# A change to a kernel

A Trainium2 kernel in Tile. Each change is traced through the code before it is run; then its result is given, and at the end why.

## The inputs

From the reference program:

~~~python
D_MODEL = 1024
BATCH = 1
SEQ = 512
DEPTH = 1
GRID_W = 64
CTX_LEN = 256
D_MIX = D_MODEL
GLA_WIDTH = D_MIX // 2
POOL_WIDTH = D_MIX - GLA_WIDTH
GLA_HEADS = 4
GLA_DV = GLA_WIDTH // GLA_HEADS
GLA_DK = GLA_DV // 2
GLA_QK = GLA_HEADS * GLA_DK
GATE_RANK = 16
GATE_NORMALIZER = 16.0
GLA_CHUNK = 64
POOL_GROUPS = 4
POOL_GC = POOL_WIDTH // POOL_GROUPS
POOL_WINDOWS = (2, 4, 8, 16)
N_EXPERTS = 32
TOP_K = 4
D_FF = D_MODEL
SWIGLU_LIMIT = 7.0
SWIGLU_ALPHA = 1.702
EXPERT_BLOCK = 128
N_MOD = 6
EPS = 1e-6
D_IN = 2 * GLA_QK + 2 * GLA_WIDTH + 2 * GATE_RANK + POOL_WIDTH
SPLIT_POINTS = (GLA_QK, 2 * GLA_QK, 2 * GLA_QK + GLA_WIDTH, 2 * GLA_QK + 2 * GLA_WIDTH,
                2 * GLA_QK + 2 * GLA_WIDTH + GATE_RANK, 2 * GLA_QK + 2 * GLA_WIDTH + 2 * GATE_RANK)
DEPTH_2 = 2
MIX_WIDTH = 2 * D_MODEL
FOURIER_WIDTH = MIX_WIDTH // 2
N_FOURIER_GROUPS = 4
FOURIER_GROUP = FOURIER_WIDTH // N_FOURIER_GROUPS
ATTN_WIDTH = MIX_WIDTH - FOURIER_WIDTH
HEAD_DIM = 128
def setup_inputs(seed=0):
    out = dict(first_inputs(seed))
    for name, value in second_inputs(seed + 1).items():
        if name != "x":
            out[name + "_2"] = value
    return out
def setup_inputs(seed=0):
    import zlib
    import numpy as np
    out = dict(_drawn_inputs(seed))
    spreads = {}
    factors = {'norm_mix_w': 4.42,
     'norm_mlp_w': 2.998,
     'gla_norm_w': 7.949,
     'b_router': 4.036,
     'b_gu': 8.0,
     'b_down': 8.0,
     'even_norm_2': 6.114,
     'q_gain_2': 8.0,
     'k_gain_2': 8.0,
     'odd_norm_2': 13.984,
     'gate_a_b_2': 64.0,
     'gate_x_b_2': 62.292,
     'final_norm_2': 7.999,
     'conv_b_2': 6.208}
    for name, (base, spread) in spreads.items():
        noise = np.random.default_rng([zlib.crc32(name.encode()), seed]).standard_normal(out[name].shape)
        drawn = base * np.exp(spread * noise) if base else spread * noise
        out[name] = __import__('jax').numpy.asarray(drawn.astype(out[name].dtype))
    for name, factor in factors.items():
        out[name] = (out[name] * factor).astype(out[name].dtype)
    return out
~~~

## The kernel

This version passes the check below. Parts that the changes do not touch are left out, as marked.

~~~python
from contextlib import ExitStack
import numpy as np
import concourse.bass as bass
import concourse.tile as tile
from concourse import mybir
from concourse._compat import with_exitstack
F32 = mybir.dt.float32
F32R = mybir.dt.float32r
BF = mybir.dt.bfloat16
I32 = mybir.dt.int32
U8 = mybir.dt.uint8
AF = mybir.ActivationFunctionType
OP = mybir.AluOpType
# ... lines 14 to 16 left out
D = 1024
T = 512
NT = 4
KT = 8
EPS = 1e-6
WINDOWS = (2, 4, 8, 16)
NE = 32
# ... lines 24 to 26 left out
SLOTS = 96
# ... lines 28 to 34 left out
def constants():
# ... lines 36 to 68 left out
    for n, w in enumerate(WINDOWS):
        lo = w // 2
        hi = w - 1 - lo
# ... lines 72 to 90 left out
def bcast(ap, n, off=0, parts=128):
    return bass.AP(tensor=ap.tensor, offset=ap.offset + off, ap=[[0, parts], [1, n]])
class Ctx:
    pass
def setup(ctx, tc, I, C, S):
    nc = S.nc = tc.nc
    S.tc, S.I, S.C = tc, I, C
    S.const = ctx.enter_context(tc.tile_pool(name="const", bufs=1, reuse_waits="tile"))
    S.dram = ctx.enter_context(tc.tile_pool(name="scratch", bufs=1, space=DRAM))
    k = S.const.tile([128, K_COLS], F32, name="cst_k")
    nc.sync.dma_start(k, C["cst_k"])
    S.k = k
    S.ident = k[:, K_ID:K_ID + 128]
    S.h2d = S.dram.tile([T, D], F32, name="h2d")
    S.ydr = S.dram.tile([T + SLOTS, D], F32, name="ydr")
    S.mhalf = S.const.tile([128, 8], F32, name="mhalf")
    nc.gpsimd.memset(S.mhalf, -0.5)
    S.vt1 = S.const.tile([128, 128], F32, name="vt1")
# ... lines 109 to 114 left out
    S.act_prev = r.ins
    return r
def split(S, hi, lo, src):
    if S.any:
        S.nc.any.tensor_copy(hi, src)
    else:
        S.nc.scalar.copy(hi, src)
    S.nc.vector.tensor_tensor(lo, src, hi.bitcast(F32), op=OP.subtract)
def mm3(S, ps, lh, ll, rh, rl, start, stop):
    mm = S.nc.tensor.matmul
    mm(ps, lh, rh, start=start, stop=False)
    mm(ps, lh, rl, start=False, stop=False)
    mm(ps, ll, rh, start=False, stop=stop)
class Weights:
    def __init__(self, S, ctx, words, raw, name, order=None):
        self.S, self.words, self.raw = S, words, raw
# ... lines 131 to 135 left out
    def open_parts(self, ctx, parts, name, order=None):
        self.parts, self.m, self.more = parts, 0, None
# ... lines 138 to 141 left out
    def pair(self):
        m = self.m % (self.parts + (self.more is not None))
        self.m += 1
        if m == self.parts:
            return [self.more.tile([128, self.words], F32R, name=n, tag="more" + n) for n in ("whi", "wlo")]
# ... lines 147 to 149 left out
        S = self.S
# ... lines 151 to 164 left out
    def get(self, view, shape):
        S = self.S
        rv = self.early.pop(0) if self.early else self.load(view, shape)
        n = int(np.prod(shape[1:]))
        hi, lo = self.pair()
# ... lines 170 to 181 left out
def phase_a(S):
    nc, tc, I, C = S.nc, S.tc, S.I, S.C
    x, cx = I["x"][0], I["ctx"][0]
    w_ada, w_in = I["w_ada"][0], I["w_in"][0]
    mm = nc.tensor.matmul
    pool = lambda c, name: c.enter_context(tc.tile_pool(name=name, bufs=1, reuse_waits="tile"))
    psum = lambda c, name: c.enter_context(tc.tile_pool(name=name, bufs=1, space=PSUM, reuse_waits="tile"))
    with ExitStack() as ax:
        W = Weights(S, ax, 1024, 4, "a_w")
# ... lines 191 to 200 left out
        adr = S.adr = S.dram.tile([4, D], F32, name="adr")
# ... lines 202 to 230 left out
        def token_major(n, c0, kn, p, tiles, src, ahead=False):
# ... lines 232 to 244 left out
            for k0 in range(0, KT, kn):
                wh, wl = nxt
# ... lines 247 to 280 left out
            bank = lambda name: ps.tile([128, 512], F32, name=name, tag="bank", bufs=8)
# ... lines 282 to 412 left out
        bank = lambda name: ps.tile([128, 512], F32, name=name, tag="g", bufs=4)
# ... lines 414 to 421 left out
        def pools():
            pp.extend(fbank(f"pp{m}") for m in range(4))
            for k0 in (0, 2, 4, 6):
                wh, wl = W.get(cols(1568, 512, k0, 2), [128, 2, 512])
# ... lines 426 to 477 left out
        def decays(i):
            tk = slice(i * 128, (i + 1) * 128)
# ... lines 480 to 508 left out
        def scores(i, E):
            for d in range(2):
                p = bank("pA")
                rows = slice(d * 64, (d + 1) * 64)
                for h in range(4):
                    mm(p[:, h * 128:(h + 1) * 128], E[rows, 1, h, :], E[rows, 0, h, :], start=True, stop=True)
                nc.vector.copy_predicated(Z[:, d], msk[:, d, None, :].to_broadcast([128, 4, 128]),
# ... lines 516 to 522 left out
        for m in range(4):
            act(S, gs[:, m], gs[:, m], AF.Silu)
            nc.vector.tensor_tensor(gs[:, m], gs[:, m], gnw[:, None, :].to_broadcast([128, 4, 128]), op=OP.mult)
        with ExitStack() as a1:
# ... lines 527 to 531 left out
            split(S, wp[:, 0], wp[:, 1], r)
            St = big.tile([128, 8, 4, 128], F32, name="St", tag="xTl")
            prev = None
            for s in range(11):
# ... lines 536 to 539 left out
                for h in range(4):
                    for d, (ti, half) in ((0, cf), (1, cb)):
                        r = slice(half * 64, half * 64 + 64)
                        mm(p[d * 64:(d + 1) * 64, h * 128:(h + 1) * 128], kdec[r, ti, h, d, :],
                           v[r, ti, h * 128:(h + 1) * 128], start=True, stop=True)
                cur = late.tile([128, 4, 128], F32, name="stt", tag="stt", bufs=2)
                if prev is None:
# ... lines 547 to 552 left out
                if s >= 3:
                    nc.scalar.copy(St[0:64, s - 3], cur[0:64])
                    nc.scalar.copy(St[64:128, 10 - s], cur[64:128])
# ... lines 556 to 561 left out
        attend_out(S, ax, fin, big, late, mt, W, bank, fbank, adr, acol, wp, A, v, Q2, St, gs, mTp)
def windows(S, pl, g, pp, mTp):
    nc, C = S.nc, S.C
    def ranges(steps, n):
        need = [(8, 8 + n)]
        for a, b in reversed(steps[1:]):
            lo, hi = need[0]
            need.insert(0, (lo - a, hi + b))
# ... lines 570 to 576 left out
    nc.scalar.copy(P0[:, :, 8:72], pp.rearrange("p (r c) -> p r c", r=8))
    V = pl.tile([128, 16, 64], F32, name="V0", tag="V", bufs=2)
    if g < 3:
        eng.memset(V[:, 0:4, :], 0.0)
        eng.memset(V[:, 12:16, :], 0.0)
    cur = P0
    for l, ((a, b), (lo, hi)) in enumerate(zip(steps, ranges(steps, 64))):
        if l == lv - 1:
            eng.tensor_tensor(V[:, 4:12, :], cur[:, :, lo - a:hi - a], cur[:, :, lo + b:hi + b], op=OP.add)
        else:
            n = pl.tile([128, 8, 80], F32, name="Ph", tag="Ph", bufs=2)
            eng.tensor_tensor(n[:, :, lo:hi], cur[:, :, lo - a:hi - a], cur[:, :, lo + b:hi + b], op=OP.add)
            cur = n
    if g < 3:
        for (a, b), (lo, hi) in zip(steps, ranges(steps, 8)):
            n = pl.tile([128, 16, 64], F32, name="Pv", tag="V", bufs=2)
            lo, hi = lo - 4, hi - 4
            eng.tensor_tensor(n[:, lo:hi, :], V[:, lo - a:hi - a, :], V[:, lo + b:hi + b, :], op=OP.add)
            V = n
        tot = V[:, 4:12, :]
    else:
        for n in (4, 2, 1):
            eng.tensor_tensor(V[:, 4:4 + n, :], V[:, 4:4 + n, :], V[:, 4 + n:4 + 2 * n, :], op=OP.add)
        tot = V[:, 4:5, :].to_broadcast([128, 8, 64])
    m = pl.tile([128, 8, 64], F32, name="mean", tag="mean", bufs=1)
    nc.scalar.dma_start(m.rearrange("p r c -> p (r c)"), bcast(C["cst_rc"], T, off=g * T))
    eng.tensor_tensor(m, tot, m, op=OP.mult)
    eng.tensor_tensor(m, m, P0[:, :, 8:72], op=OP.subtract)
    split(S, mTp[:, 0, g, :], mTp[:, 1, g, :], m.rearrange("p r c -> p (r c)"))
def pool_out(S, wp, bank, g, mTp):
# ... lines 607 to 611 left out
    nc.vector.scalar_tensor_tensor(mTp[:, 1, g, :], p, sc, mTp[:, 0, g, :].bitcast(F32), op0=OP.mult, op1=OP.subtract)
def attend_out(S, ax, fin, big, late, mt, W, bank, fbank, adr, acol, wp, A, v, Q2, St, gs, mTp):
    nc, tc, I = S.nc, S.tc, S.I
    mm = nc.tensor.matmul
# ... lines 616 to 620 left out
    nc.gpsimd.dma_start(g1b, bcast(adr, D, off=0))
    br = fin.tile([128, NE], F32, name="br")
    last = nc.gpsimd.dma_start(br, bcast(I["b_router"], NE))
    with tc.issue_after(last.ins):
        nc.gpsimd.dma_start(S.ydr[T:, :], x[0:SLOTS])
# ... lines 626 to 630 left out
    V = S.V
    for c, val in ((1, None), (2, 1.0)):
        for i in range(NT):
            nc.gpsimd.memset(V[:, i, :, c], 128.0 * i if val is None else val)
    nc.gpsimd.tensor_copy(V[:, :, :, 0], S.k[:, K_P:K_P + 1, None].to_broadcast([128, NT, NE]))
# ... lines 636 to 641 left out
    swr = big.tile([128, 2 * D + KT * NE], F32, name="sw", tag="qk")
    sw = swr[:, 0:2 * D].rearrange("p (a d) -> p a d", a=2)
    wr = swr[:, 2 * D:].rearrange("p (k e) -> p k e", k=KT)
    mTg = mt.tile([128, 2, 4, T], F32R, name="mTg", tag="xTh")
    on = {}
    def attended(i):
        p = bank("po")
        for h in range(4):
            e = slice(h * 128, (h + 1) * 128)
            mm(p[:, e], A[:, i, h, :], v[:, i, e], start=True, stop=False, skip_group_check=True)
            for c in range(2):
                cc = 2 * i + c
                tk = slice(cc * 64, cc * 64 + 64)
                mm(p[c * 64:c * 64 + 64, e], Q2[:, h, tk], St[:, cc, h, :], start=False, stop=True,
# ... lines 656 to 665 left out
    def turned(i):
        p2 = bank("pot")
        for h in range(4):
            nc.tensor.transpose(p2[:, h * 128:(h + 1) * 128], on[i][:, h, :], S.ident)
        tk = slice(i * 128, (i + 1) * 128)
        split(S, mTg[:, 0, :, tk], mTg[:, 1, :, tk], p2.rearrange("p (h t) -> p h t", h=4))
# ... lines 672 to 674 left out
    for h in range(2):
        cells = [fbank("pw") for _ in range(NT)]
        for k0 in (0, 2):
            wh, wl = nxt
# ... lines 679 to 684 left out
            for k in range(2):
                kk = k0 + k
                for i in range(NT):
                    tk = slice(i * 128, (i + 1) * 128)
                    mm3(S, cells[i], mTp[:, 0, kk, tk], mTp[:, 1, kk, tk], wh[:, k, :], wl[:, k, :], kk == 0, kk == 3)
# ... lines 690 to 694 left out
        for i in range(NT):
            add(i, slice(h * 512, (h + 1) * 512), cells[i])
# ... lines 697 to 699 left out
    for h in range(2):
        for k0 in (0, 2):
            r = W.load(wout(k0, h), [128, 2, 512])
            split(S, wo[h][0][:, k0:k0 + 2, :], wo[h][1][:, k0:k0 + 2, :], r)
    nc.gpsimd.dma_start(wr, I["w_router"][0].rearrange("(k p) e -> p k e", p=128))
    p = bank("pbr")
    for k in range(KT):
        mm(p[:, :NE], acol[:, 8 + k:9 + k].to_broadcast([128, 128]), wr[:, k, :], start=k == 0, stop=k == KT - 1)
    nc.vector.tensor_tensor(br, p[:, :NE], br, op=OP.add)
    nc.vector.tensor_tensor(wr, wr, acol[:, 16:24, None].to_broadcast([128, KT, NE]), op=OP.mult)
    plg, hT, ss, h2 = {}, {}, {}, {}
    def projected(i, h):
        tk = slice(i * 128, (i + 1) * 128)
        p = fbank("pw2")
        for k in range(4):
            mm3(S, p, mTg[:, 0, k, tk], mTg[:, 1, k, tk], wo[h][0][:, k, :], wo[h][1][:, k, :], k == 0, k == 3)
        c = slice(h * 512, (h + 1) * 512)
# ... lines 717 to 727 left out
    def scored(i, h):
        if h == 0:
            hT[i] = late.tile([128, KT, 128], F32, name="hT", tag=("Z", "Q2")[i % 2])
            plg[i] = bank("plg")
        p = bank("pht")
        for k in range(4):
            nc.tensor.transpose(p[:, k * 128:(k + 1) * 128], x1[:, i, (h * 4 + k) * 128:(h * 4 + k + 1) * 128], S.ident)
        nc.scalar.copy(hT[i][:, h * 4:h * 4 + 4, :], p.rearrange("p (k t) -> p k t", k=4))
        for k in range(h * 4, h * 4 + 4):
            mm(plg[i][:, :NE], hT[i][:, k, :], wr[:, k, :], start=k == 0, stop=k == KT - 1)
    def routed(i):
        tk = slice(i * 128, (i + 1) * 128)
# ... lines 740 to 743 left out
        nc.vector.scalar_tensor_tensor(lg, plg[i][:, :NE], rs, br, op0=OP.mult, op1=OP.add)
        nc.vector.scalar_tensor_tensor(h2[i], h2[i], rs, sw[:, 0], op0=OP.mult, op1=OP.add)
        S.h2d_last = nc.gpsimd.dma_start(S.h2d[tk, :], h2[i]).ins
        nc.gpsimd.dma_start(S.ydr[tk, :], x1[:, i, :])
        if S.dbg:
            nc.sync.dma_start(S.dbg["logits"][tk, :], lg)
            nc.sync.dma_start(S.dbg["h2"][tk, :], h2[i])
# ... lines 751 to 759 left out
    def weighted(i, lg, m8, nm, e4):
        nc.vector.tensor_scalar(nm[:, 0:1], m8[:, 0:1], -1.0, None, op0=OP.mult)
        act(S, e4, m8[:, 0:4], AF.Exp, bias=nm[:, 0:1], accum_out=nm[:, 1:2])
        wd = fin.tile([128, NE], F32, name="wd", tag="wd", bufs=1)
        act(S, wd, lg, AF.Exp, bias=nm[:, 0:1])
        nc.vector.reciprocal(nm[:, 2:3], nm[:, 1:2])
        nc.vector.scalar_tensor_tensor(wd, wd, nm[:, 2:3], maskb[:, i, :], op0=OP.mult, op1=OP.mult)
        for c in range(3):
            nc.vector.tensor_copy(V[:, i, :, 3 + c], wd)
            if c < 2:
                nc.vector.tensor_tensor(wd, wd, V[:, i, :, 3 + c], op=OP.subtract)
    def placed(i):
        p = bank("ppos")
        for j in range(i + 1):
            mm(p[:, :NE], ltb if j == i else onesb, maskb[:, j, :], start=j == 0, stop=j == i)
# ... lines 775 to 777 left out
    for n, dst in ((1, sw[:, 0]), (2, sw[:, 1])):
        nc.gpsimd.dma_start(dst, bcast(adr, D, off=n * D))
    nmw = late.tile([128, D], F32, name="nmw", tag="E")
    nc.scalar.dma_start(nmw, bcast(I["norm_mlp_w"], D))
# ... lines 782 to 797 left out
    for i in range(NT):
        mm(p[:SLOTS, 0:2], oh0[:, i], V[:, i, 0, 0:2], start=i == 0, stop=i == NT - 1)
    t = late.tile([SLOTS, 2], F32, name="tk0", tag="ss4", bufs=2)
    nc.vector.tensor_copy(t, p[:SLOTS, 0:2])
    S.first = nc.vector.tensor_tensor(S.gi0, t[:, 0:1], t[:, 1:2], op=OP.add).ins
    weighted(NT - 1, *last)
    p = bank("pcnt")
    for j in range(NT):
        mm(p[:, :NE], onesb, maskb[:, j, :], start=j == 0, stop=j == NT - 1)
    nc.vector.tensor_copy(S.cnt, p[:, :NE])
def tables(S, pl, bank, b):
    nc = S.nc
    es = slice(b * 4, b * 4 + 4)
    oh = pl.tile([128, NT, 4, SLOTS], BF, name="oh", tag="oh", bufs=1)
    iota = S.k[:, None, K_IOTA:K_IOTA + SLOTS].to_broadcast([128, 4, SLOTS])
    for i in range(NT):
        nc.vector.tensor_tensor(oh[:, i], iota, S.pos[:, i, es, None].to_broadcast([128, 4, SLOTS]), op=OP.is_equal)
    p = bank("ptab")
    for e in range(4):
        for i in range(NT):
            nc.tensor.matmul(p[:SLOTS, e * 6:e * 6 + 6], oh[:, i, e, :], S.V[:, i, b * 4 + e, :], start=i == 0, stop=i == NT - 1)
    sl = pl.tile([SLOTS, 4, 6], F32, name="sl", tag="sl", bufs=2)
    nc.vector.tensor_copy(sl, p[:SLOTS, 0:24].rearrange("p (e c) -> p e c", e=4))
    t = pl.tile([SLOTS, 4, 4], F32, name="tsl", tag="tsl", bufs=2)
    tok, sct = t[:, :, 0], t[:, :, 1]
    nc.vector.tensor_tensor(tok, sl[:, :, 0], sl[:, :, 1], op=OP.add)
    nc.vector.tensor_copy(S.gi[:, es], tok)
    nc.vector.scalar_tensor_tensor(sct, sl[:, :, 2], S.k[:SLOTS, K_NSLOT:K_NSLOT + 1], tok, op0=OP.mult, op1=OP.add)
    nc.vector.tensor_scalar(S.si[:, es], sct, S.k[:SLOTS, K_SLOT:K_SLOT + 1], None, op0=OP.add)
    nc.vector.tensor_tensor(sct, sl[:, :, 3], sl[:, :, 4], op=OP.add)
    nc.vector.tensor_tensor(S.wt[:, es], sct, sl[:, :, 5], op=OP.add)
# ... lines 829 to 842 left out
    S.over = n, x, j1
def overflow(S, pl, ps, bank, W):
    nc, tc, I = S.nc, S.tc, S.I
    mm = nc.tensor.matmul
    n, x, j1 = S.over
    ow = [t.bitcast(F32) for t in W.pair()]
    with tc.If(n > 0), tc.For_i(0, n):
# ... lines 850 to 862 left out
        nc.sync.dma_start(pe[:, :, None], S.pos[:, :, bass.ds(e, 1)])
        nc.sync.dma_start(ve[:, :, None, :], S.V[:, :, bass.ds(e, 1), :])
        nc.vector.tensor_tensor(be, j1, r[:, 1:2], op=OP.subtract)
        nc.vector.tensor_scalar(be, be, float(SLOTS), None, op0=OP.mult)
        nc.vector.tensor_scalar(pe, pe, be, None, op0=OP.subtract)
        oh = pl.tile([128, NT, 4, SLOTS], BF, name="oh", tag="oh", bufs=1)
        iota = S.k[:, None, K_IOTA:K_IOTA + SLOTS].to_broadcast([128, NT, SLOTS])
        nc.vector.tensor_tensor(oh[:, 0], iota, pe[:, :, None].to_broadcast([128, NT, SLOTS]), op=OP.is_equal)
        p = bank("optab")
        for i in range(NT):
            mm(p[:SLOTS, 0:6], oh[:, 0, i, :], ve[:, i, :], start=i == 0, stop=i == NT - 1)
        sl = pl.tile([SLOTS, 10], F32, name="osl")
        oi = pl.tile([SLOTS, 2], I32, name="ooi")
        nc.vector.tensor_copy(sl[:, 0:6], p[:SLOTS, 0:6])
        nc.vector.tensor_tensor(sl[:, 6:7], sl[:, 0:1], sl[:, 1:2], op=OP.add)
        nc.vector.tensor_copy(oi[:, 0:1], sl[:, 6:7])
        nc.vector.scalar_tensor_tensor(sl[:, 7:8], sl[:, 2:3], S.k[:SLOTS, K_NSLOT:K_NSLOT + 1], sl[:, 6:7],
                                       op0=OP.mult, op1=OP.add)
        nc.vector.tensor_scalar(oi[:, 1:2], sl[:, 7:8], S.k[:SLOTS, K_SLOT:K_SLOT + 1], None, op0=OP.add)
        nc.vector.tensor_tensor(sl[:, 8:9], sl[:, 3:4], sl[:, 4:5], op=OP.add)
        nc.vector.tensor_tensor(sl[:, 9:10], sl[:, 8:9], sl[:, 5:6], op=OP.add)
        xo = pl.tile([SLOTS, D], F32, name="xg", tag="xg", bufs=2)
        nc.gpsimd.indirect_dma_start(out=xo, out_offset=None, in_=S.h2d,
                                     in_offset=bass.IndirectOffsetOnAxis(ap=oi[:, 0:1], axis=0))
        def turned(src, tag):
            t = pl.tile([128, KT, SLOTS], F32, name="o" + tag, tag=tag, bufs=2)
            for h in range(2):
                p = bank("ot")
                for k in range(4):
                    kk = h * 4 + k
                    nc.tensor.transpose(p[:, k * SLOTS:(k + 1) * SLOTS], src[:, kk * 128:(kk + 1) * 128], S.ident[:SLOTS, :SLOTS])
                nc.scalar.copy(t[:, h * 4:h * 4 + 4, :], p[:, :4 * SLOTS].rearrange("p (k t) -> p k t", k=4))
            return t
        def weights(view, n, k):
            w = ow[k % 2][:, :n]
            nc.sync.dma_start(w, view.rearrange("o p c -> (o p) c"))
            return w
        def bias(view, n):
            b = pl.tile([SLOTS, D], F32, name="ob", tag="y", bufs=2)
            nc.sync.dma_start(b, view.to_broadcast([SLOTS, D]))
            return b
        xt = turned(xo, "xTh")
        p = ps.tile([SLOTS, 2048], F32, name="opgu", tag="gu", bufs=1)
        for k in range(KT):
            w = weights(I["w_gu"][0, bass.ds(e, 1), k * 128:(k + 1) * 128, :], 2048, k)
            for c in range(4):
                mm(p[:, c * 512:(c + 1) * 512], xt[:, k, :], w[:, c * 512:(c + 1) * 512], start=k == 0, stop=k == KT - 1)
        g = pl.tile([SLOTS, D], F32, name="g", tag="g", bufs=1)
        u = pl.tile([SLOTS, D], F32, name="u", tag="u", bufs=1)
        nc.vector.tensor_tensor(g, p[:, 0:D], bias(I["b_gu"][0, bass.ds(e, 1), 0:D], 0), op=OP.add)
        nc.vector.tensor_tensor(u, p[:, D:2 * D], bias(I["b_gu"][0, bass.ds(e, 1), D:2 * D], 1), op=OP.add)
        nc.vector.tensor_scalar(g, g, 7.0, None, op0=OP.min)
        nc.scalar.activation(g, g, AF.Silu, scale=ALPHA)
        nc.vector.tensor_scalar(u, u, 7.0, -7.0, op0=OP.min, op1=OP.max)
        nc.vector.scalar_tensor_tensor(u, u, 1.0, g, op0=OP.add, op1=OP.mult)
        nc.vector.tensor_scalar(u, u, 1.0 / ALPHA, None, op0=OP.mult)
        at = turned(u, "xTl")
        p = ps.tile([SLOTS, D], F32, name="opd", tag="dn", bufs=1)
        for k in range(KT):
# ... lines 922 to 929 stand in the diff
    nc, tc, I = S.nc, S.tc, S.I
# ... lines 931 to 938 stand in the diff
        ps = bx.enter_context(tc.tile_pool(name="b_ps", bufs=1, space=PSUM, reuse_waits="tile"))
        def bank(name):
            return ps.tile([128, 512], F32, name=name, tag="tr", bufs=2)
# ... lines 942 to 948 stand in the diff
            gi = S.gi[:, e:e + 1] if gi is None else gi
            S.gathered = nc.gpsimd.indirect_dma_start(out=xg[e], out_offset=None, in_=S.h2d,
                                         in_offset=bass.IndirectOffsetOnAxis(ap=gi, axis=0)).ins
        def turn(src, dst, e, name, bufs, scale=1.0):
            dst[e] = [pl.tile([128, KT, SLOTS], F32R, name=name + n, tag=name + n, bufs=bufs) for n in "hl"]
            for h in range(2):
                p = bank("p" + name)
                for k in range(4):
                    kk = h * 4 + k
                    nc.tensor.transpose(p[:, k * SLOTS:(k + 1) * SLOTS], src[:, kk * 128:(kk + 1) * 128], S.ident[:SLOTS, :SLOTS])
                hi, lo = [t[:, h * 4:h * 4 + 4, :] for t in dst[e]]
                p = p[:, :4 * SLOTS].rearrange("p (k t) -> p k t", k=4)
                if scale == 1.0:
                    split(S, hi, lo, p)
# ... lines 963 to 971 stand in the diff
                for h in (32, 96):
                    nc.vector.tensor_tensor(bt[h:h + 32], br[h:h + 32], bt[h:h + 32].bitcast(F32), op=OP.subtract)
        def gate_up(e, between):
            p = ps.tile([SLOTS, 2048], F32, name="pgu", tag="gu", bufs=1)
            xh, xl = xT.pop(e)
            for k in range(KT):
                if k in between:
                    between[k]()
                wh, wl = held.pop(0) if held else W.get(I["w_gu"][0, e, k * 128:(k + 1) * 128, :], [128, 2048])
                for a, w in ((xh, wh), (xh, wl), (xl, wh)):
                    for c in range(4):
# ... lines 983 to 989 stand in the diff
            u = pl.tile([SLOTS, D], F32, name="u", tag="u", bufs=1)
            nc.vector.tensor_scalar(g, p[:, 0:D], 7.0, None, op0=OP.min)
            nc.scalar.activation(g, g, AF.Silu, scale=ALPHA)
            nc.vector.tensor_scalar(u, p[:, D:2 * D], 7.0, -7.0, op0=OP.min, op1=OP.max)
            nc.vector.scalar_tensor_tensor(u, u, 1.0, g, op0=OP.add, op1=OP.mult)
# ... lines 995 to 1002 stand in the diff
                               [128, 2, D])
                for k in range(2):
# ... lines 1005 to 1013 stand in the diff
        ahead = [I["w_gu"][0, e, k * 128:(k + 1) * 128, :] for e in range(2) for k in range(KT)]
# ... lines 1015 to 1031 stand in the diff
        held = [W.get(I["w_gu"][0, 0, k * 128:(k + 1) * 128, :], [128, 2048]) for k in range(HN)]
# ... lines 1033 to 1043 stand in the diff
                ac[e] = swiglu(e, p)
                if e == 6:
                    vectors(S, pl, bank)
                if e + 2 < NE:
                    gather(e + 2)
            if e > 0:
                down(e - 1)
            if e < NE:
                turn(ac.pop(e), aT, e, "aT", 1, 1.0 / ALPHA)
def turned(S, pl, bank, xT, i, xn):
    nc = S.nc
    tk = slice(i * 128, (i + 1) * 128)
    for h in range(2):
        p = bank("pxn")
        for k in range(4):
            c = slice((h * 4 + k) * 128, (h * 4 + k + 1) * 128)
            nc.tensor.transpose(p[:, k * 128:(k + 1) * 128], xn[:, c], S.ident)
        split(S, xT[0][:, h * 4:h * 4 + 4, tk], xT[1][:, h * 4:h * 4 + 4, tk], p.rearrange("p (k t) -> p k t", k=4))
def project_tm(S, W, bank, w, xT, c0, n=512):
    p = [bank("pjt") for _ in range(NT)]
    kn = 1024 // n
    for k0 in range(0, KT, kn):
        wh, wl = W.get(w[k0 * 128:(k0 + kn) * 128, c0:c0 + n].rearrange("(k p) c -> p k c", p=128), [128, kn, n])
        for k in range(kn):
            kk = k0 + k
            for m in range(NT):
                c = slice(m * 128, (m + 1) * 128)
                mm3(S, p[m][:, :n], xT[0][:, kk, c], xT[1][:, kk, c], wh[:, k, :], wl[:, k, :], kk == 0, kk == KT - 1)
    return p
def project_fm(S, W, bank, w, xT, c0, nt=1, between=lambda: None):
    p = [bank("pjf") for _ in range(2)]
    ks = []
    for k0 in range(0, KT, 4):
        ks.append(W.get(w[k0 * 128:(k0 + 4) * 128, c0:c0 + 256].rearrange("(k p) c -> p k c", p=128), [128, 4, 256]))
    for t in range(nt):
        tk = slice(t * T // nt, (t + 1) * T // nt)
        if t == 1:
            between()
        for kk in range(KT):
            wh, wl = ks[kk // 4]
            for m in range(2):
                c = slice(m * 128, (m + 1) * 128)
                mm3(S, p[m][:, tk], wh[:, kk % 4, c], wl[:, kk % 4, c], xT[0][:, kk, tk], xT[1][:, kk, tk],
                    kk == 0, kk == KT - 1)
    return p
def mixed(S, pl, bufs, src):
    sh = pl.tile([128, T], F32R, name="sh", tag="sh", bufs=bufs)
    sl = pl.tile([128, T], F32R, name="sl", tag="sl", bufs=bufs)
    split(S, sh, sl, src)
    return sh, sl
class OutProj:
    def __init__(self, S, W, banks, w, src, cells, first, last):
        self.S, self.W, self.w, self.src = S, W, w, src
        self.p = banks and dict(zip(cells, banks))
        self.cells, self.first, self.last = cells, first, last
    def go(self, k, wh, wl, sh, sl, c):
        i, h = c
        tk, cs = slice(i * 128, (i + 1) * 128), slice(h * 512, (h + 1) * 512)
        mm3(self.S, self.p[c], sh[:, tk], sl[:, tk], wh[:, cs], wl[:, cs], k == self.first, k == self.last)
    def parts(self, pl, k, tags, bufs):
        sh, sl = [pl.tile([128, T], F32R, name="s" + n, tag=t, bufs=bufs) for n, t in zip("hl", tags)]
        split(self.S, sh, sl, self.src[:, k, :])
        return sh, sl
    def run(self, pl, ks, tags=("sh", "sl"), bufs=3):
        for k in ks:
            wh, wl = self.W.get(self.w[k * 128:(k + 1) * 128, :], [128, D])
            sh, sl = self.parts(pl, k, tags, bufs)
            for c in self.cells:
                self.go(k, wh, wl, sh, sl, c)
    def by_cell(self, pl, ks, done=lambda c: None):
        held = []
        for k in ks:
            r = self.W.load(self.w[k * 128:(k + 1) * 128, :], [128, D])
            wh, wl = [pl.tile([128, D], F32R, name="wk" + n, tag="wk" + n, bufs=len(ks)) for n in "hl"]
            split(self.S, wh, wl, r)
            held.append((k, wh, wl, *self.parts(pl, k, ("kh", "kl"), len(ks))))
# ... lines 1120 to 1124 left out
    nc, I = S.nc, S.I
# ... lines 1126 to 1133 left out
def vectors(S, pl, bank):
# ... lines 1135 to 1139 left out
    for src, dst, n in ((r2, S.v2, 112), (r3, S.v3, 80)):
        p = bank("pvt")
        nc.tensor.transpose(p[:, :n], src, S.ident[:n, :n])
# ... lines 1143 to 1161 left out
    nc.vector.tensor_scalar(S.spp, s, 8.0, None, op0=OP.mult)
def spectra_loads(S, W, fpl):
    nc, I, C = S.nc, S.I, S.C
# ... lines 1165 to 1172 left out
def spectra(S, W, ws, bank, tmp, fw):
    nc = S.nc
    dc = W.get(None, [128, 2, 512])
    S.gd = S.dram.tile([4, 256, 512], F32, name="gd")
    out = []
    for g in range(4):
        if g % 2 == 0:
            wc = [ws[:, g * 2 + n:g * 2 + n + 2] for n in (0, 2)]
            split(S, *wc, fw[g // 2])
            wc = [t.rearrange("p g (k c) -> p g k c", k=2) for t in wc]
        o = tmp[:, g * 2:g * 2 + 2, :]
        for m in range(2):
            p = bank("pG")
            for cs in range(2):
                for k in range(2):
                    c = slice(cs * 256 + m * 128, cs * 256 + (m + 1) * 128)
                    mm3(S, p[:, cs * 256:(cs + 1) * 256], dc[0][:, k, c], dc[1][:, k, c], wc[0][:, g % 2, k, :],
                        wc[1][:, g % 2, k, :], k == 0, k == 1)
            nc.scalar.copy(o[:, m, :], p)
        out.append(o)
    return out
def fourier(S, W, bank, bank2, fin, ds, mix, gates):
    nc, tc, I, C = S.nc, S.tc, S.I, S.C
    with ExitStack() as fx:
        pl = fx.enter_context(tc.tile_pool(name="f_pool", bufs=1, reuse_waits="tile"))
        for m in range(8 - 2 * len(gates)):
            act(S, mix[:, m, :], mix[:, m, :], AF.Silu)
        def channels(g):
            fi = [pl.tile([128, 2, T], F32R, name="fi" + n, tag="fi" + n, bufs=2) for n in "hl"]
            split(S, fi[0], fi[1], fin[:, g * 2:g * 2 + 2, :])
            Gh, Gl = W.get(S.gd[g].rearrange("(k p) c -> p k c", p=128), [128, 2, 512])
            Y = [pl.tile([128, 2, 2, 256], F32R, name="Y" + n, tag="Y" + n, bufs=2) for n in "hl"]
            for cs in range(2):
                p = bank("pY")
                c = slice(cs * 256, cs * 256 + 256)
                for i in range(2):
                    tk = slice(cs * 256 + i * 128, cs * 256 + i * 128 + 128)
                    for k in range(2):
                        mm3(S, p[:, i * 256:(i + 1) * 256], fi[0][:, k, tk], fi[1][:, k, tk], Gh[:, k, c], Gl[:, k, c],
                            k == 0, k == 1)
                split(S, Y[0][:, cs], Y[1][:, cs], p.rearrange("p (i c) -> p i c", i=2))
            p = bank("pyt")
            for m in range(2):
                c = slice(m * 128, (m + 1) * 128)
# ... lines 1217 to 1224 left out
        def positions(g, Y, yt):
            for m in range(2):
                pe, po = bank2("pEv"), bank2("pOd")
                c = slice(m * 128, (m + 1) * 128)
                for p, cs, dcs in ((pe, 0, slice(0, 258)), (po, 1, slice(258, 514))):
                    for k in range(2):
                        nn = dcs.stop - dcs.start
                        mm3(S, p[:, :nn], Y[0][:, cs, k, c], Y[1][:, cs, k, c], ds[0][:, k, dcs], ds[1][:, k, dcs],
                            k == 0, k == 1)
                ev = pl.tile([128, 258], F32, name="ev", tag="ev", bufs=2)
                for a in range(2):
                    act(S, ev[:, a::2], pe[:, a:258:2], AF.Identity, bias=yt[:, m, a:a + 1])
# ... lines 1237 to 1239 left out
                nc.vector.tensor_tensor(fm[:, 257:512], ev[:, 255:0:-1], po[:, 255:0:-1], op=OP.subtract)
# ... lines 1241 to 1249 left out
def rotary_loads(S, tpl, pl):
    nc, I, C = S.nc, S.I, S.C
    tabs = []
    for n, gname in enumerate(("q_gain_2", "k_gain_2")):
# ... lines 1254 to 1256 left out
        nc.sync.dma_start(gb.rearrange("p a b c -> p (a b c)"), bcast(I[gname], 128))
# ... lines 1258 to 1267 left out
def attention(S, W, bank, bank2, w, xT, pk, mix, fin, ds, tabs, tpl, late):
    nc, tc, I, C = S.nc, S.tc, S.I, S.C
    scale = 128.0 ** -0.5
    with ExitStack() as tx:
        pl = tx.enter_context(tc.tile_pool(name="t_pool", bufs=1, reuse_waits="tile"))
        kT = [pl.tile([128, 2, T], F32R, name="kT" + n) for n in "hl"]
        vv = [pl.tile([128, NT, 256], F32R, name="vv" + n) for n in "hl"]
        def rotate(p, nh, i, tab, ss):
# ... lines 1276 to 1281 left out
            cos = tab[:, i, 0, None, :].to_broadcast([128, nh, 128])
            nc.vector.tensor_tensor(a, pv, cos, op=OP.mult)
            for ax in range(2):
                o = slice(ax * 64, ax * 64 + 64)
                src = pv[:, :, o].rearrange("p h (b c) -> p h b c", b=2)[:, :, ::-1, :]
                sin = tab[:, i, 1, o].rearrange("p (b c) -> p b c", b=2)[:, None].to_broadcast([128, nh, 2, 32])
# ... lines 1288 to 1290 left out
        def queries(pq):
            qT = [pl.tile([128, 4, T], F32R, name="qT" + n, tag="qT" + n, bufs=1) for n in "hl"]
            qs = pl.tile([128, NT, 4], F32, name="qs", tag="qs", bufs=2)
            for i in range(NT):
                tk = slice(i * 128, (i + 1) * 128)
# ... lines 1296 to 1298 left out
                for h in range(4):
                    nc.tensor.transpose(p[:, h * 128:(h + 1) * 128], a[:, h, :], S.ident)
                split(S, qT[0][:, :, tk], qT[1][:, :, tk], p.rearrange("p (h t) -> p h t", h=4))
# ... lines 1302 to 1304 left out
        def head(kv, h, qT, qs):
            PT = [q.tile([128, NT, T], F32R, name="PT" + n, tag="PT" + n, bufs=1) for n, q in (("h", tpl), ("l", pl))]
            for i in range(NT):
                tk = slice(i * 128, (i + 1) * 128)
                p = bank2("psc")
                mm3(S, p, qT[0][:, h, tk], qT[1][:, h, tk], kT[0][:, kv, :], kT[1][:, kv, :], True, True)
# ... lines 1311 to 1314 left out
                act(S, P, p, AF.Exp, scale=qs[:, i, h:h + 1], bias=mx[:, 1:2], accum_out=mx[:, 2:3])
# ... lines 1316 to 1318 left out
                for k in range(4):
                    nc.tensor.transpose(p2[:, k * 128:(k + 1) * 128], P[:, k * 128:(k + 1) * 128], S.ident)
                split(S, PT[0][:, :, tk], PT[1][:, :, tk], p2.rearrange("p (k t) -> p k t", k=4))
            p = bank2("ppv")
            for k in range(4):
                c = slice(kv * 128, (kv + 1) * 128)
# ... lines 1325 to 1327 left out
        for i in range(NT):
            tk = slice(i * 128, (i + 1) * 128)
            split(S, vv[0][:, i, :], vv[1][:, i, :], pk[i][:, 256:512])
# ... lines 1331 to 1336 left out
            for h in range(2):
                nc.tensor.transpose(p[:, h * 128:(h + 1) * 128], a[:, h, :], S.ident)
            split(S, kT[0][:, :, tk], kT[1][:, :, tk], p[:, :256].rearrange("p (h t) -> p h t", h=2))
# ... lines 1340 to 1344 left out
        def extra(n):
            p = project_fm(S, W, bank, w, xT, n * 256)
            for m in range(2):
                if n < 4:
                    folded(fin[:, n * 2 + m, :], p[m])
                elif n < 8 - late:
                    nc.scalar.copy(mix[:, (n - 4) * 2 + m, :], p[m])
                else:
                    act(S, mix[:, (n - 4) * 2 + m, :], p[m], AF.Silu)
        def folded(dst, p):
            u = pl.tile([128, 256], F32, name="fold", tag="fold", bufs=2)
            nc.scalar.copy(u, p[:, 256:512])
            nc.scalar.copy(dst[:, 0:512:256], p[:, 0:512:256])
            for o, op in ((0, OP.add), (256, OP.subtract)):
                nc.vector.tensor_tensor(dst[:, o + 1:o + 256], p[:, 1:256], u[:, 255:0:-1], op=op)
        for k in range(2):
            r = W.load(C["cst_dft"][k * 128:(k + 1) * 128, :], [128, 514])
            split(S, ds[0][:, k, :], ds[1][:, k, :], r)
# ... lines 1363 to 1373 left out
def rglru(S, W, bank, bank2, pl, xT, y, tail, between):
    nc, tc, I = S.nc, S.tc, S.I
    w = I["odd_w_in_2"][0]
    def inputs(g):
        xcs = []
        for m2 in range(2):
            px = project_fm(S, W, bank, w, xT, g * 512 + m2 * 256, nt=2 if g == 0 else 1,
                            between=between if g + m2 == 0 else lambda: None)
            for m in range(2):
# ... lines 1383 to 1386 left out
                nc.scalar.activation(xc, p, AF.Identity, scale=cw(2), bias=S.v2[:, 64 + b:65 + b])
                for j, o, r in ((0, slice(2, T), slice(0, T - 2)), (1, slice(1, T), slice(0, T - 1)),
                                (3, slice(0, T - 1), slice(1, T))):
# ... lines 1390 to 1392 left out
    def gate_weights(g):
        gw = []
        for d in range(2):
# ... lines 1396 to 1401 left out
            split(S, *t, r)
# ... lines 1403 to 1410 left out
    for g in range(4):
# ... lines 1412 to 1414 left out
        for m in range(4):
# ... lines 1416 to 1419 left out
            split(S, xh, xl, xc)
            for d in range(2):
                out = []
                for n in range(2):
# ... lines 1424 to 1427 left out
                    act(S, t, p, AF.Sigmoid, bias=S.v3[:, o:o + 1])
# ... lines 1429 to 1457 left out
def phase_c(S, out):
    nc, tc, I = S.nc, S.tc, S.I
    S.act_prev = None
    xd = S.dram.tile([T, D], F32, name="xd")
    with ExitStack() as cx:
        W = Weights(S, cx, 1024, 5, "c_w")
# ... lines 1464 to 1469 left out
        def parts(px):
            return [px.tile([128, KT, T], F32R, name="xT" + n) for n in "hl"]
        with ExitStack() as px1:
# ... lines 1473 to 1480 left out
            fpl = px1.enter_context(tc.tile_pool(name="c_fin", bufs=1, reuse_waits="tile"))
# ... lines 1482 to 1487 left out
            with ExitStack() as lx:
                xT = parts(lx.enter_context(tc.tile_pool(name="c_xT", bufs=1, reuse_waits="tile")))
                tpl = lx.enter_context(tc.tile_pool(name="c_tab", bufs=1, reuse_waits="tile"))
                with ExitStack() as nx:
# ... lines 1492 to 1502 left out
                    def keys(i):
                        tk = slice(i * 128, (i + 1) * 128)
                        pk.append((bank, bank, half[0], half[0])[i]("pk"))
                        for k in range(KT):
                            wh, wl = [t[:, k % 2, :] for t in kvw[k // 2]]
                            mm3(S, pk[i], xT[0][:, k, tk], xT[1][:, k, tk], wh, wl, k == 0, k == KT - 1)
                    for i in range(NT):
                        tk = slice(i * 128, (i + 1) * 128)
# ... lines 1511 to 1535 left out
                ds = [fpl.tile([128, 2, 514], F32R, name=n, tag=n) for n in ("dsh", "dsl")]
# ... lines 1537 to 1539 left out
        xT = parts(xpool.enter_context(tc.tile_pool(name="c_xT2", bufs=1, reuse_waits="tile")))
        ps = cx.enter_context(tc.tile_pool(name="c_ps2", bufs=1, space=PSUM, reuse_waits="tile"))
        bank = lambda name: ps.tile([128, 512], F32, name=name, tag="pj", bufs=4)
# ... lines 1543 to 1621 left out
def tile_kernel(ctx: ExitStack, tc, I, C, out, dbg=None, stages="abc"):
    S = Ctx()
    S.dbg = dbg
    S.dbg_a = "a" in stages
    S.ctx = ctx
    S.act_prev, S.any = None, False
    setup(ctx, tc, I, C, S)
    S.v2 = S.const.tile([128, 112], F32, name="v2")
    S.v3 = S.const.tile([128, 80], F32, name="v3")
    S.spn = S.const.tile([128, 32], F32, name="spn")
    S.spp = S.const.tile([128, 32], F32, name="spp")
    with ExitStack() as rx:
        rt = rx.enter_context(tc.tile_pool(name="routing", bufs=1, side="right", reuse_waits="tile"))
        S.V = rt.tile([128, NT, NE, 6], BF, name="V")
        S.pos = rt.tile([128, NT, NE], F32, name="pos")
        S.cnt = rt.tile([128, NE], F32, name="cnt")
        S.gi0 = rt.tile([SLOTS, 1], I32, name="gi0")
# ... lines 1639 to 1643 left out
        pl = ctx.enter_context(tc.tile_pool(name="dbg", bufs=1))
# ... lines 1645 to 1660 left out
    arrays, I, C = {}, {}, {}
# ... lines 1662 to 1672 left out
~~~

## The check

Each version is built for the chip and then run in the instruction-level simulator with its race detector on. The run must end, and the outputs must be finite and agree with the reference within bounds. A version can fail by a data race, a semaphore race, a deadlock, NaN or inf, wrong values, a read of memory that it has not written, or a refusal by the build. The simulator fills memory that was never written with NaN and refuses most reads of bytes that still belong to an earlier tile. Tile gives a tile its slot at its first write; tiles of one tag take their slots in the order in which the code first writes them, while other ready work may be reordered; a deadlock over slots is found when the kernel is built. The race detector takes semaphore waits and drains, with what follows from them, as order. Queue order serves between TensorE's matmuls and transposes, except in the row-tile case below; on another engine it does not order a compute instruction's write after an earlier compute instruction's read, whatever the distance. It also counts as data races, when nothing orders them, two engines on one PSUM bank and 32-partition quadrant, reads included; two matmuls from different row tiles of one tiling mode into one bank and quadrant; and two Pool instructions in which different Q7 cores both read or both write the same 16 partitions, the cores being counted from each operand's start partition. A wait on an engine's compute instruction covers its earlier compute instructions. Most reads of SBUF or PSUM bytes last written under another tensor's name are refused, padding included.

## Change 1, to the kernel above

~~~diff
--- before.py
+++ after.py
@@ -922,8 +922,7 @@
             w = weights(I["w_down"][0, bass.ds(e, 1), k * 128:(k + 1) * 128, :], D, k)
             for c in range(2):
                 mm(p[:, c * 512:(c + 1) * 512], at[:, k, :], w[:, c * 512:(c + 1) * 512], start=k == 0, stop=k == KT - 1)
-        nc.vector.tensor_tensor(g, p, bias(I["b_down"][0, bass.ds(e, 1), :], 2), op=OP.add)
-        nc.vector.scalar_tensor_tensor(g, g, sl[:, 9:10], S.g2b, op0=OP.mult, op1=OP.mult)
+        nc.vector.scalar_tensor_tensor(g, p, sl[:, 9:10], S.g2b[:SLOTS], op0=OP.mult, op1=OP.mult)
         nc.gpsimd.indirect_dma_start(out=S.ydr, out_offset=bass.IndirectOffsetOnAxis(ap=oi[:, 1:2], axis=0),
                                      in_=g, in_offset=None, compute_op=OP.add)
 def phase_b(S):
@@ -931,8 +930,9 @@
     mm = nc.tensor.matmul
     with ExitStack() as bx:
         bp = bx.enter_context(tc.tile_pool(name="b_bias", bufs=1, reuse_waits="tile"))
-        bt = bp.tile([128, 1536], F32R, name="bt")
-        br = bp.tile([128, 1536], F32, name="br")
+        bt = bp.tile([128, D], F32R, name="bt")
+        br = bp.tile([128, D], F32, name="br", tag="br")
+        dr = bp.tile([128, D], F32, name="dr", tag="dr")
         W = Weights(S, bx, 2048, 9, "b_w", (2, 3, 0, 1, 4, 5, 8, 6, 7))
         W.open_parts(bx, 4, "b_wp", (0, 1, 2, 3, 4, 7, 6, 5))
         pl = bx.enter_context(tc.tile_pool(name="b_pool", bufs=1, reuse_waits="tile"))
@@ -942,7 +942,7 @@
         S.gi = pl.tile([SLOTS, NE], I32, name="gi")
         S.si = pl.tile([SLOTS, NE], I32, name="si")
         S.wt = pl.tile([SLOTS, NE], F32, name="wt")
-        S.g2b = pl.tile([SLOTS, D], F32, name="g2b")
+        S.g2b = pl.tile([128, D], F32, name="g2b")
         xg, xT, aT, ac = {}, {}, {}, {}
         def gather(e, gi=None):
             xg[e] = pl.tile([SLOTS, D], F32, name="xg", tag="xg", bufs=2)
@@ -963,9 +963,40 @@
                 else:
                     nc.scalar.mul(hi, p, scale)
                     nc.vector.scalar_tensor_tensor(lo, p, scale, hi.bitcast(F32), op0=OP.mult, op1=OP.subtract)
-        def bias(p, e, c, b, start, stop):
-            lhs = sel[:, b // 3, e:e + 1].to_broadcast([128, SLOTS])
-            mm(p[:, c * 512:(c + 1) * 512], lhs, bt[:, b % 3 * 512:(b % 3 + 1) * 512], start=start, stop=stop)
+        def bias(p, e, c):
+            r = slice(c // 2 * 64, c // 2 * 64 + 64)
+            lhs = sel[r, c // 2, e:e + 1].to_broadcast([64, SLOTS])
+            mm(p[:, c * 512:(c + 1) * 512], lhs, bt[r, c % 2 * 512:(c % 2 + 1) * 512], start=False, stop=True)
+        def down_biases():
+            bd = bp.tile([128, D], F32R, name="bd", tag="br")
+            hi = slice(64, 128)
+            nc.scalar.copy(bd[hi], dr[hi])
+            nc.vector.tensor_tensor(bd[96:128], dr[96:128], bd[96:128].bitcast(F32), op=OP.subtract)
+            yield
+            w = pl.tile([128, NT, 128], F32, name="wexp", tag="u", bufs=1)
+            nc.vector.memset(w, 0.0)
+            for n in (64, 96):
+                nc.vector.tensor_tensor(w[:, :, n:n + 32], S.V[:, :, :, 3], S.V[:, :, :, 4], op=OP.add)
+                nc.vector.tensor_tensor(w[:, :, n:n + 32], w[:, :, n:n + 32], S.V[:, :, :, 5], op=OP.add)
+            p = bank("pwx")
+            for i in range(NT):
+                nc.tensor.transpose(p[:, i * 128:(i + 1) * 128], w[:, i], S.ident)
+            wT = bp.tile([128, 2, T], F32R, name="wT", tag="dr")
+            split(S, wT[hi, 0], wT[hi, 1], p[hi])
+            yield
+            for i in range(NT):
+                t = pl.tile([128, D], F32, name="yb", tag="y", bufs=2)
+                tk = slice(i * 128, (i + 1) * 128)
+                for h in range(2):
+                    c = slice(h * 512, (h + 1) * 512)
+                    p = bank("pyb")
+                    mm(p, wT[hi, 0, tk], bd[hi, c], start=True, stop=False)
+                    mm(p, wT[64:96, 1, tk], bd[64:96, c], start=False, stop=True)
+                    nc.vector.tensor_tensor(t[:, c], p, S.g2b[:, c], op=OP.mult)
+                    if h == 0:
+                        yield
+                nc.gpsimd.dma_start(S.ydr[tk, :], t, accum_op=OP.add)
+                yield
         def biases():
             with tc.issue_after(S.first):
                 nc.scalar.copy(bt, br)
@@ -983,7 +1014,7 @@
                         mm(p[:, c * 512:(c + 1) * 512], a[:, k, :], w[:, c * 512:(c + 1) * 512],
                            start=k == 0 and w is wh and a is xh, stop=False)
             for c in range(4):
-                bias(p, e, c, c, False, True)
+                bias(p, e, (c & 1) * 2 + c // 2)
             return p
         def swiglu(e, p):
             g = pl.tile([SLOTS, D], F32, name="g", tag="g", bufs=1)
@@ -995,8 +1026,6 @@
             return u
         def down(e):
             p = ps.tile([SLOTS, D], F32, name="pd", tag="dn", bufs=1)
-            for c in range(2):
-                bias(p, e, c, 4 + c, True, False)
             ah, al = aT.pop(e)
             for k0 in range(0, KT, 2):
                 wh, wl = W.get(I["w_down"][0, e, k0 * 128:(k0 + 2) * 128, :].rearrange("(k p) c -> p k c", p=128),
@@ -1005,9 +1034,9 @@
                     for a, w in ((ah, wh), (ah, wl), (al, wh)):
                         for c in range(2):
                             mm(p[:, c * 512:(c + 1) * 512], a[:, k0 + k, :], w[:, k, c * 512:(c + 1) * 512],
-                               start=False, stop=k0 + k == KT - 1 and a is al)
+                               start=k0 + k == 0 and w is wh and a is ah, stop=k0 + k == KT - 1 and a is al)
             y = pl.tile([SLOTS, D], F32, name="y", tag="y", bufs=2)
-            nc.vector.scalar_tensor_tensor(y, p, S.wt[:, e:e + 1], S.g2b, op0=OP.mult, op1=OP.mult)
+            nc.vector.scalar_tensor_tensor(y, p, S.wt[:, e:e + 1], S.g2b[:SLOTS], op0=OP.mult, op1=OP.mult)
             nc.gpsimd.indirect_dma_start(out=S.ydr, out_offset=bass.IndirectOffsetOnAxis(ap=S.si[:, e:e + 1], axis=0),
                                          in_=y, in_offset=None, compute_op=OP.add)
         sel = pl.tile([128, 2, NE], F32R, name="sel")
@@ -1015,17 +1044,16 @@
         W.ahead(ahead[:SH], [128, 2048])
         with tc.issue_after(W.last):
             for h in range(0, 64, 32):
-                bgu, bdn = I["b_gu"][0], I["b_down"][0]
-                nc.sync.dma_start(br[h:h + 32], bgu[:, 0:1536])
-                nc.sync.dma_start(br[64 + h:96 + h, 0:512], bgu[:, 1536:2048])
-                nc.sync.dma_start(br[64 + h:96 + h, 512:1536], bdn)
+                for n in range(2):
+                    nc.sync.dma_start(br[n * 64 + h:n * 64 + h + 32], I["b_gu"][0][:, n * D:(n + 1) * D])
+                nc.sync.dma_start(dr[64 + h:96 + h], I["b_down"][0])
         S.ahead = W.last
         with tc.issue_after(S.h2d_last):
             W.ahead(ahead[SH:AH], [128, 2048], nc.gpsimd)
         nc.vector.tensor_copy(sel.rearrange("p h e -> p (h e)"), S.k[:, K_SEL:K_SEL + 64])
         gather(0, S.gi0)
         with tc.issue_after(S.gathered):
-            nc.gpsimd.dma_start(S.g2b, bcast(S.adr, D, off=3 * D, parts=SLOTS))
+            nc.gpsimd.dma_start(S.g2b, bcast(S.adr, D, off=3 * D))
         with tc.issue_after(S.gathered):
             overflows(S, pl)
         overflow(S, pl, ps, bank, W)
@@ -1033,11 +1061,14 @@
         tables(S, pl, bank, 0)
         gather(1)
         turn(xg.pop(0), xT, 0, "xT", 2)
+        more = down_biases()
         for e in range(NE + 1):
             if e < NE:
                 between = {BK: biases} if e == 0 else {}
                 if e % 4 == 0 and e // 4 + 1 < NE // 4:
                     between[TK] = lambda: tables(S, pl, bank, e // 4 + 1)
+                if 9 <= e < 20:
+                    between[3] = lambda: next(more, None)
                 if e + 1 < NE:
                     between[XK] = lambda: turn(xg.pop(e + 1), xT, e + 1, "xT", 2)
                 p = gate_up(e, between)
~~~

### Trace

1. The diff, hunk by hunk.
 - Overflow: the `b_down` add goes. `g` is now formed from PSUM `p`, `sl[:, 9:10]` and `S.g2b[:SLOTS]`.
 - Pool `b_bias`: `bt` and `br` shrink from 1536 to 1024 words, `dr` of 1024 words is added, with tags "br" and "dr".
 - `S.g2b` goes from 96 to 128 partitions.
 - `bias` becomes a 64-row matmul. `down_biases` is new: tiles `bd` (tag "br"), `wexp` (tag "u"), `wT` (tag "dr"), `yb` (tag "y"), PSUM tag "tr", and an accumulating DMA to `S.ydr`.
 - `gate_up`: bias order 0, 2, 1, 3. `down`: the biases go and the start flag moves.
 - The loads of `br` and `dr`, the `g2b` broadcast, and the main loop with `between[3]`.

2. Does the new bias pool fit? Before: 2 × 6144 = 12288 bytes per partition. After: 3 × 4096 = 12288. `bd` is 4096 in tag "br"; `wT` is 2 × 512 × 4 = 4096 in tag "dr". `wexp` is 2048 in tag "u", which already holds 4096. `yb` is 4096 in tag "y", the size of `y`. `g2b` grows in partitions only. There is no byte growth.

3. Are `br` and `dr` fully written before their reads? For h = 0, 32 and n = 0, 1, the destination starts are 0, 64, 32 and 96, each 32 rows by 1024. All of `br` is covered, so `nc.scalar.copy(bt, br)` reads written bytes. `dr` gets rows 64–95 and 96–127, and only `dr[hi]` is read. Rows 0–63 stay unwritten and unread.

4. Does the new `bias` select the right rows? Rows 0–63 hold columns 0:1024 twice, the second copy becoming the residual through `for h in (32, 96)`; rows 64–127 hold columns 1024:2048 alike. c = 0 takes rows 0–63, columns 0:512; c = 1 columns 512:1024; c = 2 and 3 take rows 64–127. This puts bias column block c into `p` block c. The old call used `sel[:, 0]` with rows 0–63 carrying `bgu[:, 0:1536]` and `sel[:, 1]` with the upper rows, so `sel[r, c // 2]` keeps the matching half. The table itself is in left-out lines.

5. Do two row tiles meet in a bank? The order `(c & 1) * 2 + c // 2` gives 0, 2, 1, 3. Banks 0 and 1 receive row tile 0 only, banks 2 and 3 row tile 64 only. The earlier matmuls there are 128-row ones, of another tiling mode. The next expert reuses the banks only after `swiglu` has read them, which Tile orders. No same-mode clash appears.

6. Does `down` still open its groups? At k0 = 0, k = 0, pair (ah, wh), c = 0 and c = 1 each start with `start=True`, one bank each. (ah, wl) fails `w is wh`; (al, wh) fails `a is ah`; k0 + k = 1 fails the first term. Stop falls on k = 7 with `al`. By the Trainium skill's PSUM page, a first matmul with the clear flag overwrites, and the rest add.

7. `down_biases`, first call (e = 9). `bd[hi]` takes the "br" slot; `br` was last read by `biases` at e = 0. The subtract reads `dr[96:128]` and `bd[96:128]`, the same quadrant, and leaves the residual. `dr` is finished with before `wT` is written.

8. Second call (e = 10). `wexp` takes tag "u". Is the previous `u` dead? Iteration 9 ends with `turn(ac.pop(e), ...)`, so `u` of expert 9 is read before this point in code order, and `swiglu(10)` comes later. No cycle arises. The memset covers columns 0–63, so the transposes read defined data. Columns 64–95 and 96–127 hold V3 + V4 + V5, the three bfloat16 pieces of the masked weight; each sum goes to fp32. `S.V` stays live, since `tables` reads it later as well.

9. The transpose puts expert e at partitions 64 + e and 96 + e, token at column i·128 + t. `split(S, wT[hi, 0], wT[hi, 1], p[hi])` has 64 × 512 on both sides, written as F32R. Its vector subtract has one PSUM input. The Scalar and Vector accesses of that bank are ordered by Tile's dependency tracking.

10. The products: `wT[hi, 0, tk]` with `bd[hi, c]` gives whi·bhi + whi·blo. `wT[64:96, 1, tk]` with `bd[64:96, c]` adds wlo·bhi. Only wlo·blo is lost, which is negligible. Are these two row tiles in conflict? The first is a 64-row tile at 64, the second a 32-row tile at 64. The modes differ, and both begin at the same row. The check names different row tiles of one mode, so it does not apply. The SBUF starts are 64, a legal tile position for each size.

11. Is the mathematics whole? Each token gets g2 · Σ w·b_down directly, whether its expert slot overflowed or not, because `maskb` feeds V for every choice. Removing the bias from both `down` and `overflow` therefore counts it once. The dummy rows from T on do not matter to the T outputs.

12. Are all blocks emitted? The generator yields once after `bd`, once after `wT`, then twice for each of four tiles: ten yields. Calls run for e = 9 to 19, eleven. Call 3 does tile 0, first half; call 4 its second half and DMA; call 6 is tile 1's DMA; call 10 is tile 3's DMA; call 11 ends it.

13. Tag "y" with two slots: `t` lives across two iterations. At e = 11, `t` is first written, then `y(10)`; at e = 12 `t` is completed and its DMA issued, then `y(11)`. `y(10)` needs the slot of `y(9)`, whose scatter depends on nothing later. `y(11)` follows `t`'s DMA in code. The "tr" banks are read at once. No wait points backwards.

14. The accumulate against scatter hazard: the DMA page warns that an accumulating DMA beside another access of the same bytes loses updates unless its semaphore is waited for. `S.ydr` is one Tile DRAM tile; the scatters name `out=S.ydr` and the new one `S.ydr[tk, :]`, which overlap, so Tile inserts the wait. It is issued from GpSimd, where accumulation is permitted. Each row is named once.

15. Could `between[3]` replace another entry? TK and XK are in left-out lines. A TK of 3 would drop `tables` at e = 12 and 16; an XK of 3 would drop the generator. Nothing printed shows this, so it stays an open risk.

16. Overflow `g`: one PSUM input, a [96, 1] scalar and `S.g2b[:SLOTS]` in SBUF, starting at partition 0. `g2b` is loaded with the default 128 parts before either use.

17. Weighing: no printed line gives a fault. The riskiest new access is the accumulating DMA on `S.ydr[tk, :]`, closed by the overlap with `out=S.ydr` on one tracked tile. The residual doubts are the key 3 and the mixed row tile sizes. The forecast is a pass.

Verdict before the run: it passes the check (chance of passing: 79 in 100).

### Result

The version passed the check. It also gave the right result on a Trainium2 chip.

## Why change 1 passed

A near version deadlocked:

~~~text
DeadlockException: Deadlock detected!
Tile y_6238 (needed by I-6239, InstTensorScalarPtr from kernel.py::1039) is waiting for a slot of tag 'y' (without tag= or offset=, a tile's tag is its name) of pool 'b_pool' (bufs=2); all of that tag's slots are held by wT_5768, yb_6040.
Tile oh_8527 (needed by I-8528, InstTensorTensor from kernel.py::814) is waiting for a slot of tag 'oh' (without tag= or offset=, a tile's tag is its name) of pool 'b_pool' (bufs=1); all of that tag's slots are held by oh_7405.
[cut]
~~~

From that version to this one:

~~~diff
--- before.py
+++ after.py
@@ -933,5 +933,5 @@
         bt = bp.tile([128, D], F32R, name="bt")
         br = bp.tile([128, D], F32, name="br", tag="br")
-        dr = bp.tile([128, D], F32, name="dr")
+        dr = bp.tile([128, D], F32, name="dr", tag="dr")
         W = Weights(S, bx, 2048, 9, "b_w", (2, 3, 0, 1, 4, 5, 8, 6, 7))
         W.open_parts(bx, 4, "b_wp", (0, 1, 2, 3, 4, 7, 6, 5))
@@ -982,5 +982,5 @@
             for i in range(NT):
                 nc.tensor.transpose(p[:, i * 128:(i + 1) * 128], w[:, i], S.ident)
-            wT = pl.tile([128, 2, T], F32R, name="wT", tag="y", bufs=2)
+            wT = bp.tile([128, 2, T], F32R, name="wT", tag="dr")
             split(S, wT[hi, 0], wT[hi, 1], p[hi])
             yield
~~~

The place most likely to break is tag "y", with `bufs=2`. It serves both `y` of `down` and `yb` of `down_biases`. At e = 11 `yb` is first written inside `gate_up`, and `down(10)` then needs a slot for its `y`. `yb` frees its slot only after `nc.gpsimd.dma_start(S.ydr[tk, :], t, accum_op=OP.add)` at e = 12. That DMA comes after the scatter of `y(10)` in code and overlaps its `out=S.ydr`, so it waits for that scatter. `y(10)` therefore must get the second slot.

`wT = bp.tile([128, 2, T], F32R, name="wT", tag="dr")` leaves that slot free. The tile reuses the bytes of `dr`, whose readers, the copy and subtract into `bd`, finish earlier.

In the near version `wT` sat in tag "y" and stayed live until the last tile's matmuls, in call 10 at e = 18. The message says the slots are "held by wT_5768, yb_6040" while `y_6238` waits. The cycle is then `y`, its scatter, the `yb` DMA, the `yb` slot, `y`. That the two are `y(10)` and the first `yb` is likely, since the message gives no trip. The `oh_8527` wait is likely downstream.

The message names only the holders; that a slot returns only after its tile's last accessor is Tile's rule.

The trace in hindsight. Step 13 decided it: it gives `y(10)` the slot of `y(9)` while `t` spans two iterations, which is what the near version lacked. It did not join this to step 14, where the overlap on `S.ydr` makes the `yb` DMA wait for the scatter of `y(10)`; that link makes the second slot necessary. The recounts agree: 12288 bytes before and after, ten yields in eleven calls, bias order 0, 2, 1, 3. Step 15 rested on the left-out values of `TK` and `XK`; the pass settles that no needed call was lost. Step 4 left the `sel` table unseen, and the right values support it.

To carry over. When a change adds a tile to a shared tag and keeps it live across loop trips, count the slots left for the loop's own tiles. Include the ordering between their DMAs to one DRAM tile, since it can close a cycle through the slot.
